# A change to a kernel

A Trainium2 kernel in raw Bass. Each change is traced through the code before it is run; then its result is given, and at the end why.

## The inputs

From the reference program:

~~~python
D_MODEL = 1024
BATCH = 1
SEQ = 2048
DEPTH = 1
DEC_BATCH = 8
DEC_SEQ = 1
PAST_LEN = 4096
PAGE_SIZE = 128
HEAD_DIM = 64
CONV_WIDTH = D_MODEL // 4
CONV_K = 3
FOX_WIDTH = D_MODEL // 2
FOX_HEADS = FOX_WIDTH // HEAD_DIM
MEM_WIDTH = D_MODEL // 4
MEM_HEADS = MEM_WIDTH // HEAD_DIM
MEM_LEN = 256
MIX_WIDTH = CONV_WIDTH + FOX_WIDTH + MEM_WIDTH
D_FF = -(-8 * D_MODEL // (3 * 256)) * 256
Q_BLOCK = 128
EPS = 1e-6
IN_SIZES = (CONV_WIDTH, CONV_WIDTH, CONV_WIDTH, FOX_WIDTH, FOX_WIDTH, FOX_WIDTH, FOX_HEADS, MEM_WIDTH)
IN_WIDTH = sum(IN_SIZES)
kernel_name = "hymba_conv_fox_memory_decode_step"
_drawn_inputs = setup_inputs
def setup_inputs(seed: int = 0) -> dict:
    key = jax.random.key(seed)
    ks = jax.random.split(key, 24)
    n_pages = PAST_LEN // PAGE_SIZE
    n_pool = (DEC_BATCH * n_pages * 5) // 4
    f32 = jnp.float32
    nrm = lambda k, shape, s=1.0: jax.random.normal(k, shape, f32) * s
    page_table = jax.random.permutation(ks[0], n_pool)[:DEC_BATCH * n_pages].reshape(DEC_BATCH, n_pages).astype(jnp.int32)
    return {
        "x_prompt": nrm(ks[1], (BATCH, SEQ, D_MODEL)),
        "x_sample": nrm(ks[2], (DEC_BATCH, DEC_SEQ, D_MODEL)),
        "mem_prompt": nrm(ks[3], (BATCH, MEM_LEN, D_MODEL)),
        "cache_k": nrm(ks[4], (DEPTH, n_pool, PAGE_SIZE, FOX_HEADS, HEAD_DIM)),
        "cache_v": nrm(ks[5], (DEPTH, n_pool, PAGE_SIZE, FOX_HEADS, HEAD_DIM)),
        "cache_logf": jax.nn.log_sigmoid(2.0 + nrm(ks[6], (DEPTH, n_pool, PAGE_SIZE, FOX_HEADS), 1.0)),
        "state_conv": nrm(ks[7], (DEPTH, DEC_BATCH, CONV_K - 1, CONV_WIDTH)),
        "cache_mem_k": nrm(ks[8], (DEPTH, DEC_BATCH, MEM_LEN, MEM_HEADS, HEAD_DIM)),
        "cache_mem_v": nrm(ks[9], (DEPTH, DEC_BATCH, MEM_LEN, MEM_HEADS, HEAD_DIM)),
        "page_table": page_table,
        "norm1_g": 1.0 + nrm(ks[10], (DEPTH, D_MODEL), 0.1),
        "w_in": nrm(ks[11], (DEPTH, D_MODEL, IN_WIDTH), D_MODEL ** -0.5),
        "b_f": 2.0 + nrm(ks[12], (DEPTH, FOX_HEADS), 0.5),
        "conv_w": nrm(ks[13], (DEPTH, CONV_K, CONV_WIDTH), CONV_K ** -0.5),
        "mem_norm_g": 1.0 + nrm(ks[14], (DEPTH, D_MODEL), 0.1),
        "w_mem_kv": nrm(ks[15], (DEPTH, D_MODEL, 2 * MEM_WIDTH), D_MODEL ** -0.5),
        "out_norm_g": 1.0 + nrm(ks[16], (DEPTH, MIX_WIDTH), 0.1),
        "w_out": nrm(ks[17], (DEPTH, MIX_WIDTH, D_MODEL), MIX_WIDTH ** -0.5),
        "norm2_g": 1.0 + nrm(ks[18], (DEPTH, D_MODEL), 0.1),
        "w_gate": nrm(ks[19], (DEPTH, D_MODEL, D_FF), D_MODEL ** -0.5),
        "w_up": nrm(ks[20], (DEPTH, D_MODEL, D_FF), D_MODEL ** -0.5),
        "w_down": nrm(ks[21], (DEPTH, D_FF, D_MODEL), D_FF ** -0.5),
        "final_norm_g": 1.0 + nrm(ks[22], (D_MODEL,), 0.1),
    }
def setup_inputs(seed=0):
    import zlib
    import numpy as np
    out = dict(_drawn_inputs(seed))
    spreads = {}
    factors = {}
    for name, (base, spread) in spreads.items():
        noise = np.random.default_rng([zlib.crc32(name.encode()), seed]).standard_normal(out[name].shape)
        drawn = base * np.exp(spread * noise) if base else spread * noise
        out[name] = __import__('jax').numpy.asarray(drawn.astype(out[name].dtype))
    for name, factor in factors.items():
        out[name] = (out[name] * factor).astype(out[name].dtype)
    return out
~~~

## The kernel

This version passes the check below. Parts that the changes do not touch are left out, as marked.

~~~python
import itertools
from collections import namedtuple
from contextlib import ExitStack, contextmanager
import concourse.bass as bass
from concourse import mybir
F32 = mybir.dt.float32
F32R = mybir.dt.float32r
I32 = mybir.dt.int32
U32 = mybir.dt.uint32
ALU = mybir.AluOpType
ACT = mybir.ActivationFunctionType
AX = mybir.AxisListType
# ... lines 13 to 15 left out
P = 128
D = 1024
# ... lines 18 to 20 left out
FW = 512
# ... lines 22 to 25 left out
DB = 8
PAGES = 32
D_FF = 2816
DT = D // P
# ... lines 30 to 32 left out
PAIRS = FT // 2
# ... lines 34 to 71 left out
    def sb(name, shape, dt=F32):
        return ctx.enter_context(nc.sbuf_tensor(own_name(name), shape, dt))
# ... lines 74 to 104 left out
def load_fox(eng, raw, head, sems):
    eng.dma_start(raw[:, :, 0, :], head.k.rearrange("(t p) d -> p t d", p=P)).then_inc(sems[1], 16)
    eng.dma_start(raw[:, :, 1, :], head.q.rearrange("(t p) d -> p t d", p=P)).then_inc(sems[0], 16)
# ... lines 108 to 115 left out
def project_all(nc, c, io, scratch, dec, shared, common, key_pages, last_page, first_head, y_first):
    W = 428
    NB = 6
    RAWS, SPLIT, XS, OUTS, KEYS = 3, 5, 5, 4, 4
# ... lines 120 to 210 left out
    with ExitStack() as ctx:
        sb, psum = alloc(ctx, nc)
        h_hi = (c.halves[:].rearrange("p (d t) -> p d t", d=DT // 2), sb("h_hi", [P, DT // 2, 8 * P], F32R))
        h_lo = sb("h_lo", [P, DT, 8 * P], F32R)
        at = RAWS * 2 * W
        raw = common[:, 0:at].rearrange("p (r n) -> p r n", r=RAWS)
# ... lines 217 to 229 left out
        head_of, before = sb("head_of", [P, FH]), sb("tile_before", [P, NT, FH])
# ... lines 231 to 263 left out
        with stage(nc, names) as (block, s):
# ... lines 265 to 291 left out
            def _(sp):
# ... lines 293 to 297 left out
                def load_item(item):
# ... lines 299 to 302 left out
                    sp.dma_start(shape(raw[:, item % RAWS, :], item), src).then_inc(w_load[item % RAWS], 16)
                def load_keys(g):
# ... lines 305 to 317 left out
                    if at % 8 == 0:
                        b = at // 8
                        sp.dma_start(q_row[:, b % 2, :], scratch.samp[b:b + 1, QCOL:QCOL + FW].to_broadcast([P, FW])).then_inc(q_in[b % 2], 16)
# ... lines 321 to 323 left out
                def store_sample(k):
                    b = FIRST[k]
                    sp.wait_ge(s.s_out, k + 1)
                    if b == NB - 1:
                        sp.dma_start(scratch.samp[:, b * W:FCOL], samp[0:DB, 0:GATE0]).then_inc(s.s_stored, 16)
                        sp.dma_start(scratch.samp[:, FCOL:PW], samp[0:DB, GATE0 + FH:W]).then_inc(s.s_stored, 16)
                    else:
                        sp.dma_start(scratch.samp[:, b * W:(b + 1) * W], samp[0:DB, :]).then_inc(s.s_kept if k < 2 else s.s_stored, 16)
# ... lines 332 to 345 left out
                for n in steps():
# ... lines 347 to 368 left out
                    if n == OWN_AT - 3:
                        sp.wait_ge(s.squared, UNITS)
                        sp.dma_start(own_rows[0:DB, :], scratch.samp[:, QCOL:QCOL + 2 * FW]).then_inc(s.own_in, 16)
# ... lines 372 to 453 left out
            def _(act):
# ... lines 455 to 462 left out
                def split_hi(item):
# ... lines 464 to 467 left out
                    act.activation(hi[:, item % SPLIT, 0:2 * w], raw[:, item % RAWS, 0:2 * w], ACT.Copy).then_inc(s.w_hi, 1)
                def turned_hi(u, half):
# ... lines 470 to 472 left out
                    if u == SAMPLE:
                        act.wait_ge(s.ready, 2)
                        act.activation(hs_d[:, :, 0, :], src[:, 0:DT * DB].rearrange("p (d t) -> p d t", d=DT), ACT.Copy).then_inc(s.h_hi, 1)
                    else:
                        cols = slice(h_slot(u) * P, (h_slot(u) + 1) * P)
                        act.activation(h_hi[half][:, :, cols], src.rearrange("p (d t) -> p d t", d=4), ACT.Copy).then_inc(s.h_hi, 1)
                def evacuate(n):
                    half, b, _, _, _ = step_of(n)
                    for k, t in enumerate(tiles_at(n)):
# ... lines 482 to 492 left out
                        act.activation(out[:, (e - 1) % OUTS, :], src[:, 0:W], ACT.Copy).then_inc(s.evac, 1)
                def store_group(n):
                    _, b, _, _, _ = step_of(n)
                    for k, t in enumerate(tiles_at(n)):
# ... lines 497 to 500 left out
                        if b == NB - 1:
                            act.dma_start(to[:, b * W:FCOL], src[:, 0:GATE0]).then_inc(sem, 16)
                            act.dma_start(to[:, FCOL:PW], src[:, GATE0 + FH:W]).then_inc(sem, 16)
                        else:
                            act.dma_start(to[:, b * W:(b + 1) * W], src[:]).then_inc(sem, 16)
                for n in steps():
# ... lines 507 to 521 left out
                    if k is not None:
# ... lines 523 to 525 left out
                        act.activation(rows[0:2 * DB, :], ps_s[0:2 * DB, 0:W], ACT.Copy).then_inc(s.s_row, 1)
                    k = sample_block(n - 2)
                    if k is not None:
# ... lines 529 to 533 left out
                        act.activation(samp[0:DB, :], ps_g[0:DB, 0:W], ACT.Copy).then_inc(s.s_out, 1)
# ... lines 535 to 570 left out
            def _(dve):
# ... lines 572 to 584 left out
                def turned_lo(u, half):
                    k = job_index[u, half]
                    src = ps_t[:, k % 2, :]
                    dve.wait_ge(s.h_hi, k + 1)
                    if u == SAMPLE:
                        dve.tensor_tensor(hs_d[:, :, 1, :], src[:, 0:DT * DB].rearrange("p (d t) -> p d t", d=DT), hs_d[:, :, 0, :].bitcast(F32),
                                          ALU.subtract).then_inc(s.h_lo, 1)
                    else:
                        cols = slice(h_slot(u) * P, (h_slot(u) + 1) * P)
                        dve.tensor_tensor(h_lo[:, 4 * half:4 * half + 4, cols], src.rearrange("p (d t) -> p d t", d=4),
                                          h_hi[half][:, :, cols].bitcast(F32), ALU.subtract).then_inc(s.h_lo, 1)
# ... lines 596 to 703 left out
            def _(pe):
                def turn(u, half):
                    k = job_index[u, half]
                    pe.wait_ge(s.normed, u + 1)
                    if k >= 2:
                        pe.wait_ge(s.h_lo, k - 1)
# ... lines 710 to 718 left out
                def sample_products(n, w_hi, w_lo):
                    _, b, _, j, _ = step_of(n)
                    k = FIRST.index(b)
                    if j == 0:
                        pe.wait_ge(s.h_lo, 1)
# ... lines 724 to 733 left out
                for n in steps():
# ... lines 735 to 743 left out
                    for k, (t, bank) in enumerate(zip(tiles_at(n), banks_at(n))):
                        u = MEM0 + t if half == 2 else TILE0 + t
                        if j in (0, 2):
                            pe.wait_ge(s.h_lo, job_index[u, j // 2] + 1)
# ... lines 748 to 764 left out
                    if k is not None:
# ... lines 766 to 768 left out
                        pe.matmul(ps_g[0:DB, 0:W], fold[0:2 * DB, :], rows[0:2 * DB, :], start=True, stop=True).then_inc(s.s_fold, 1)
                    if n == CUM_AT + 1:
                        pe.wait_ge(s.const_done, 1)
                        pe.wait_ge(s.scanned, 1)
                        pe.wait_ge(s.h_lo, job_index[TILE0 + 7, 1] + 1)
# ... lines 774 to 852 left out
def attend(nc, c, a, io, scratch, dec, key_of, cache, last_page, y_first, first_root):
# ... lines 854 to 863 left out
        for after, item in work:
# ... lines 865 to 920 left out
        part, at = row_cols(head, i)
# ... lines 922 to 946 left out
    with ExitStack() as ctx:
        sb, psum = alloc(ctx, nc)
# ... lines 949 to 954 left out
        with stage(nc, names) as (block, s):
# ... lines 956 to 990 left out
            def _(sp):
# ... lines 992 to 1036 left out
                for n in range(SLOTS_ALL):
# ... lines 1038 to 1073 left out
                    if n == fox_rows_at:
                        sp.wait_ge(stored[0], 16 * FH)
                        sp.dma_start(y_first[:, CW:CW + FW], scratch.fox[0:P, :]).then_inc(s.fox_ahead, 16)
                    if n == last_chunk + 6:
                        sp.wait_ge(stored[0], 16 * (FH + MH))
                        sp.dma_start(y_first[:, CW + FW:D], scratch.mem[0:P, :]).then_inc(s.mem_ahead, 16)
# ... lines 1080 to 1154 left out
            def _(pe):
# ... lines 1156 to 1159 left out
                def turn_in(item):
                    raw = raw_of(item.head, item.side)
# ... lines 1162 to 1238 left out
            def _(act):
                def first_square(m):
                    at, width = first_groups[m]
                    act.activation(a.probs[:, 0, 0, D + at:D + at + width], y_first[:, at:at + width], ACT.Square, accum_out=first_root[:, m:m + 1]).then_inc(s.first_squares, 1)
# ... lines 1243 to 1320 left out
                for m, (at, width) in enumerate(first_groups):
                    act.wait_ge(s.first_root, 1 if m < 2 else 2)
                    act.activation(y_first[:, at:at + width], y_first[:, at:at + width], ACT.Copy, scale=first_root[:, m:m + 1]).then_inc(s.first_normed, 1)
            @block.vector
            def _(dve):
                waited = set()
                def lows(piece):
# ... lines 1328 to 1346 left out
                    dve.tensor_tensor_reduce(probs(piece.head, i, piece.p0, piece.p1), ps_s[:, p % 2, 0:piece.p1 - piece.p0],
                                             a.neg_cum[:, piece.p0:piece.p1], -1.0, start, ALU.add, ALU.min, low).then_inc(s.min, 1)
# ... lines 1349 to 1393 left out
def combine(nc, c, io, scratch, dec, first, y_first, first_root, stock, lead):
    N = NT + 1
    SAMP = NT
    RAWS = 4
# ... lines 1398 to 1402 left out
    groups = [(0, CW), (CW, FW), (CW + FW, MW)]
# ... lines 1404 to 1409 left out
    def turned_columns(k):
        if k == SAMP:
            return [(COLUMNS[-1] + half * WIDTHS[-1] + PROMPT[-1], half * SHARE, (half + 1) * SHARE) for half in range(2)]
        split = min(max(STARTS[-1] + PROMPT[-1] - k * P, 0), P)
        return [(k * P + t0 + shift, t0, t1) for shift, t0, t1 in ((0, 0, split), (SHARE, split, P)) if t0 < t1]
    def turned_stores(k):
        return 16 * sum(len(turned_columns(j)) for j in range(k % 2, k + 1, 2))
    with ExitStack() as ctx:
        sb, psum = alloc(ctx, nc)
# ... lines 1419 to 1421 left out
        raw = first.rearrange("p a d n -> p (a d n)").rearrange("p (r n) -> p r n", r=RAWS)
        mem_v = raw.rearrange("p a (b t c) -> p (a b) t c", b=2, t=2)
# ... lines 1424 to 1428 left out
        h_first, base_first = first_operands(c.halves)
# ... lines 1430 to 1433 left out
        at = 0
        rows, at = stock[:, at:at + PW], at + PW
        own, at = stock[:, at:at + 4 * MW].rearrange("p (r i n) -> p r i n", r=2, i=2), at + 4 * MW
        state, at = stock[:, at:at + 3 * CW].rearrange("p (k n) -> p k n", k=3), at + 3 * CW
        weighted, at = stock[:, at:at + 3 * CW].rearrange("p (k n) -> p k n", k=3), at + 3 * CW
        own_head, at = stock[:, at:at + MW], at + MW
        pick = stock[:, at:at + DB * DB].rearrange("p (a b) -> p a b", a=DB)
        at = S1 * PART
        fox_rows, at = stock[:, at:at + FW], at + FW
        new_value, at = stock[:, at:at + FW], at + FW
        last, at = stock[:, at:at + 2 * CW], at + 2 * CW
        last_u, at = stock[:, at:at + CW], at + CW
        u = stock[:, at:at + 3 * CW].rearrange("p (k n) -> p k n", k=3)
        at = PARTS_END
        gate, at = stock[:, at:at + 2 * CW].rearrange("p (k n) -> p k n", k=2), at + 2 * CW
# ... lines 1449 to 1452 left out
        parts, combos = token_parts(stock), weight_combos(stock)
# ... lines 1454 to 1459 left out
        names = ("w_in0 w_in1 w_in2 w_in3 w_hi w_lo conv_w_in conv_in0 conv_in1 y_in0 y_in1 y_in2 x_in0 x_in1 x_in2 st0 st1 st2 "
                 "high_added low_out conv conv_step squared var rstd normed turned y_hi y_lo made res "
                 "ahead h_st0 h_st1 gain_t_in x_squared x_var x_rstd x_normed h_turned h_made s_in v_in own_step state_done zeroed picked summed all_sum inverted m_made masked added link s_conv s_row last_done s_stored tokens_in tok_step t_step lead_hi lead_lo")
        with stage(nc, names) as (block, s):
# ... lines 1464 to 1468 left out
            def raw_at(d):
                if d in IN_RESIDUAL:
                    return x[:, d - 3, :]
                return raw[:, d if d < RAWS else d - 6, :]
# ... lines 1473 to 1475 left out
            def _(sp):
                def tile(k):
# ... lines 1478 to 1486 left out
                    sp.dma_start(y[k % 3][:, CW:CW + FW], scratch.fox[row:row + P, :]).then_inc(y_in[k % 3], 16)
                    sp.dma_start(y[k % 3][:, CW + FW:D], scratch.mem[row:row + P, :]).then_inc(y_in[k % 3], 16)
# ... lines 1489 to 1507 left out
                def store(k):
                    sp.wait_ge(s.res, k + 1)
                    sp.dma_start(scratch.x1[k * P:k * P + rows_of(k), :], x[0:rows_of(k), k % 3, :]).then_inc(c.last_x if k == SAMP else stored[k % 3], 16)
                def store_turned(k):
                    sp.wait_ge(s.h_made, 2 * k + 2)
                    for at, t0, t1 in turned_columns(k):
                        sp.dma_start(scratch.h2t.rearrange("(d p) t -> p d t", p=P)[:, :, at:at + t1 - t0],
                                     h_out[:, k % 2, :, t0:t1]).then_inc(h_stored[k % 2] if k < N - 2 else c.last_h, 16)
# ... lines 1516 to 1537 left out
                for k in range(N):
# ... lines 1539 to 1549 left out
                    if k == FIRST + ROUNDS + 1:
                        sp.wait_ge(s.m_made, ROUNDS)
                        for g in range(2):
                            sp.dma_start(first[:, g], gate_up_weights(io, g)).then_inc(s.ahead, 16)
# ... lines 1554 to 1575 left out
            def _(pool):
                def token_sums(k):
                    if k == N - 2:
# ... lines 1579 to 1581 left out
                        pool.tensor_tensor(parts[:, S1], parts[:, S3], parts[:, A22], ALU.add).then_inc(s.tok_step, 1)
                    elif k == N - 1:
                        pool.wait_ge(s.tok_step, 1)
                        pool.tensor_tensor(parts[:, S2], parts[:, S1], parts[:, A11], ALU.subtract).then_inc(s.tok_step, 1)
                        pool.tensor_tensor(parts[:, S3], parts[:, A11], parts[:, S3], ALU.subtract)
                def ahead_combos(g, half):
                    b11, b12, b21, b22 = weight_blocks(first[:, g])
                    t = {name: (combos, combos_second)[g][:, SLOT[name]] for name in ("t1", "t2", "t3", "t4")}
                    if half == 0:
# ... lines 1591 to 1593 left out
                        pool.tensor_tensor(t["t1"], b12, b11, ALU.subtract).then_inc(s.t_step, 1)
                        pool.tensor_tensor(t["t3"], b22, b12, ALU.subtract)
                    else:
                        pool.wait_ge(s.t_step, 2 * g + 1)
                        pool.tensor_tensor(t["t2"], b22, t["t1"], ALU.subtract).then_inc(s.t_step, 1)
                        pool.wait_ge(s.t_step, 2 * g + 2)
                        pool.tensor_tensor(t["t4"], b21, t["t2"], ALU.subtract)
# ... lines 1601 to 1615 left out
                def root(k):
                    pool.wait_ge(s.squared, k)
                    for m, (_, width) in enumerate(groups):
                        scaled = pool.tensor_scalar(rstd[:, k, m:m + 1], ss[:, k, m:m + 1], 1.0 / width, EPS, ALU.mult, ALU.add)
# ... lines 1620 to 1656 left out
                pool.wait_ge(s.lead_lo, 1)
                pool.wait_ge(s.tok_step, 2)
                pool.tensor_tensor(parts[:, A11], parts[:, A12], parts[:, S2], ALU.subtract)
            @block.scalar
            def _(act):
# ... lines 1662 to 1669 left out
                def square(k):
# ... lines 1671 to 1678 left out
                    for m, (at, width) in enumerate(groups):
                        done = act.activation(junk[:, at:at + width], y[k % 3][:, at:at + width], ACT.Square, accum_out=ss[:, k, m:m + 1])
                    done.then_inc(s.squared, 1)
                def normalise(k):
# ... lines 1683 to 1685 left out
                    for m, (at, width) in enumerate(groups):
                        done = act.activation(yn[k % 2][:, at:at + width], y[k % 3][:, at:at + width], ACT.Copy, scale=rstd[:, k, m:m + 1])
# ... lines 1688 to 1712 left out
                for d in range(RAWS + 3, DT):
                    split_hi(d)
                for k in range(1, N):
                    turned_hi(k)
                    if k + 1 < N:
# ... lines 1718 to 1724 stand in the diff
                        normalise(k + 1)
                    square_x(k - 1)
                    normalise_x(k - 1)
                for e in range(2):
                    act.wait_ge(s.made, N - 1 + e + 1)
# ... lines 1730 to 1734 left out
            def _(dve):
# ... lines 1736 to 1804 left out
                def sample_fox():
                    link(dve.tensor_tensor(by_head(new_value[0:DB, :]), by_head(rows[0:DB, VCOL:VCOL + FW]),
# ... lines 1807 to 1815 left out
                def sample_row():
# ... lines 1817 to 1819 left out
                    dve.tensor_tensor(by_head(at[:, CW:CW + FW]), by_head(new_value[0:DB, :]), dec.r_fox[0:DB, :].unsqueeze(2).to_broadcast(heads), ALU.mult)
                    dve.wait_ge(s.added, ROUNDS)
                    dve.tensor_tensor(by_head(at[:, CW + FW:D]), by_head(ps_s[0:DB, 0, :]), dec.r_mem[0:DB, :].unsqueeze(2).to_broadcast([DB, MH, HD]),
# ... lines 1823 to 1829 left out
                for k in range(N):
# ... lines 1831 to 1841 left out
                        sample_inverse()
                    if k == 5:
                        sample_fox()
                    if FIRST < k <= FIRST + ROUNDS:
                        own_rows(k - FIRST - 1)
# ... lines 1847 to 1853 stand in the diff
                sample_residual()
            @block.tensor
            def _(pe):
                def turn(k):
                    rows = yn[k % 2] if k else y_first
# ... lines 1859 to 1945 left out
WIDTHS = (344, 344, 340)
# ... lines 1947 to 1949 left out
COLUMNS = (0, 688, 1376)
SHARE = DB // 2
PAIRED = SEQ // 2
HALVES = ("a11", "a12", "a21", "a22")
ORDER = ("b11", "t2", "t3", "t1", "b21", "t4", "b22")
# ... lines 1955 to 1960 stand in the diff
LAST_STORES = 16
LEAD = 9 * max(WIDTHS)
def second_combos(lead):
    return lead[:, D:D + 2 * DT * P].rearrange("p (c d n) -> p c d n", c=4, d=DT // 2)
# ... lines 1965 to 1977 stand in the diff
    rows, turned = stock[:, at:at + P], stock[:, at + P:at + P + DT * DB].rearrange("p (d t) -> p d t", d=DT)
    at += P + DT * DB
    return rows, turned, stock[:, at:at + DB], stock[:, at + DB:at + DB + 1]
def down_halves(halves, j, pair):
    at = 2 * j * P
# ... lines 1983 to 1985 left out
def load_tokens(sp, scratch, stock, sc, first_in, others_in):
    n, part = WIDTHS[sc], token_parts(stock)
    src = scratch.h2t.rearrange("(d p) t -> p d t", p=P)
    for dst, d, half in ((A11, 0, 0), (S3, 0, 1), (A22, DT // 2, 1), (A12, DT // 2, 0)):
        at = COLUMNS[sc] + half * n
        sp.dma_start(part[:, dst, :, 0:n], src[:, d:d + DT // 2, at:at + n]).then_inc(first_in if dst == A11 else others_in, 16)
# ... lines 1992 to 1998 left out
PASSES = ("m2", "m5", "m4", "m3", "m1", "m6", "m7")
# ... lines 2000 to 2006 left out
    at = PILE * BLK
# ... lines 2008 to 2012 left out
def last_results(stock):
    return stock[:, PARTS_END:PARTS_END + 7 * max(WIDTHS)].rearrange("p (a t) -> p a t", a=7)
def down_rows(w_down):
    return w_down.rearrange("(j a p) n -> p a j n", a=2, p=P)
def gate_up(nc, c, io, scratch, raw, stock, lead):
    SC, ITEMS, M = len(WIDTHS), 2 * PAIRS, len(ORDER)
    N = SC * ITEMS
    W = max(WIDTHS)
    H = DT // 2
# ... lines 2022 to 2034 stand in the diff
        last_out = last_results(stock)
        ps = psum("ps_gate_up", [P, 8, BLK])
        source_of = (A11, S2, S3, S1, A12, A22, S2)
        names = ("w_in0 w_in1 t_step t_made t_hi t_lo b_hi b_lo d_lo a11_in h_in s_step h_hi h_lo b_first done p1 u2 u3 u4 c22 c11 c21 c12 silu "
                 "quarter summed act stored sum_stored s_stored ahead t2_hi t2_lo tail_in tail_var tail_rooted root_out root_in tail_turned tail_step tail_out")
        with stage(nc, names) as (block, s):
            w_in = (s.w_in0, s.w_in1)
            def source(sc, m):
                return part[:, source_of[m] if sc or m < M - 1 else A11, :, 0:WIDTHS[sc]]
            def width(g):
                return WIDTHS[g // ITEMS]
# ... lines 2046 to 2050 left out
                return last_out[:, 0:3] if g == N - 1 else sil[:, 0:3]
            def stored_before(q):
                return 16 * sum(len(run_pieces(k // PAIRS)) for k in range(q))
            def all_but_sample(g):
                return PROMPT[g // ITEMS]
            def done(g, name):
# ... lines 2057 to 2062 stand in the diff
                return ap.rearrange("p m d n -> p (m d) n")
            def h_part(m, low, n):
                return h_rest[low][:, m - 1, :, 0:n] if m else h_first[:, low, :, 0:n]
            def operands(b, name):
                if b == 0 and name == "b11":
                    return base_first[:, 0], base_first[:, 1]
                at = SLOT[name] if name in SLOT else BASE[b][name]
                return w_hi[b][:, at], w_lo[b][:, at]
            def s_combo(eng, sc, name):
                n = WIDTHS[sc]
# ... lines 2073 to 2078 left out
                elif name == "s2":
                    eng.wait_ge(s.s_step, step + 1)
                    eng.tensor_tensor(x[S2], x[S1], x[A11], ALU.subtract).then_inc(s.s_step, 1)
                elif name == "s3":
                    eng.wait_ge(s.s_step, step + 2)
                    eng.tensor_tensor(x[S3], x[A11], x[S3], ALU.subtract).then_inc(s.s_step, 1)
                else:
                    eng.wait_ge(s.s_step, step + 3)
                    eng.wait_ge(s.h_lo, M * sc + 1)
                    eng.tensor_tensor(x[S2], x[A12], x[S2], ALU.subtract).then_inc(s.s_step, 1)
            @block.sync
            def _(sp):
                def weights(g):
# ... lines 2092 to 2096 left out
                    sp.dma_start(raw[:, g % 2], gate_up_weights(io, g)).then_inc(w_in[g % 2], 16)
                def tokens(sc):
                    sp.wait_ge(s.h_lo, M * sc - 1)
# ... lines 2100 to 2103 left out
                def down_ahead():
                    pile, acts, _ = down_buffers(stock)
                    sp.wait_ge(s.h_lo, M * SC - 1)
# ... lines 2107 to 2109 left out
                sp.wait_ge(c.last_x, 16)
# ... lines 2111 to 2113 left out
                for g in range(N):
# ... lines 2115 to 2121 left out
                    if g == 5:
                        sp.wait_ge(s.tail_step, 2)
                        h2t = scratch.h2t.rearrange("(d p) t -> p d t", p=P)
                        for half in range(2):
                            at = COLUMNS[-1] + half * WIDTHS[-1] + PROMPT[-1]
# ... lines 2127 to 2133 left out
                    if is_up(g) and g < N - 1:
# ... lines 2135 to 2142 left out
                        if g // ITEMS == SC - 1:
                            sp.dma_start(scratch.act_s[:, j].rearrange("p s (a t) -> p (s a) t", a=2),
                                         act_out[:, :, all_but_sample(g):width(g)]).then_inc(s.s_stored, 16)
# ... lines 2146 to 2150 left out
            def _(pool):
                def combos(g):
                    if g >= N:
                        return
                    b11, b12, b21, b22 = weight_blocks(raw[:, g % 2])
                    t = {name: combo[:, SLOT[name]] for name in ("t1", "t2", "t3", "t4")}
                    pool.wait_ge(w_in[g % 2], 16 * (g // 2))
                    pool.wait_ge(s.t_lo, g)
                    pool.tensor_tensor(t["t1"], b12, b11, ALU.subtract).then_inc(s.t_step, 1)
                    pool.tensor_tensor(t["t3"], b22, b12, ALU.subtract)
                    pool.wait_ge(s.t_step, 2 * g - 3)
                    pool.tensor_tensor(t["t2"], b22, t["t1"], ALU.subtract).then_inc(s.t_step, 1)
                    pool.wait_ge(s.t_step, 2 * g - 2)
                    pool.tensor_tensor(t["t4"], b21, t["t2"], ALU.subtract).then_inc(s.t_made, 1)
                def base_lo(g):
# ... lines 2166 to 2170 left out
                    b, hi, lo = raw[:, g % 2], w_hi[g % 2], w_lo[g % 2]
                    if g % 2:
                        at = BASE[1]["b11"]
                        pool.tensor_tensor(shape(lo[:, at:at + 2]), b[:, :, 0:P], shape(hi[:, at:at + 2]).bitcast(F32), ALU.subtract).then_inc(s.b_lo, 1)
                        return
                    at = BASE[0]["b21"]
                    pool.tensor_tensor(base_first[:, 1], b[:, 0:H, 0:P], base_first[:, 0].bitcast(F32), ALU.subtract)
                    pool.tensor_tensor(lo[:, at], b[:, H:DT, 0:P], hi[:, at].bitcast(F32), ALU.subtract).then_inc(s.b_lo, 1)
# ... lines 2179 to 2191 left out
            def _(act):
                def combos_hi(g):
                    if g >= N:
                        return
                    if g >= 2:
                        act.wait_ge(s.t_made, g - 1)
                        act.wait_ge(s.done, M * (g - 1))
# ... lines 2199 to 2204 left out
                def base_hi(g):
                    if g >= N:
                        return
                    if g >= 2:
                        act.wait_ge(w_in[g % 2], 16 * (g // 2))
                        act.wait_ge(s.done, M * (g - 1))
                    if g == 1:
                        act.wait_ge(c.last_x, 16)
                    hi, b, at, last = w_hi[g % 2], raw[:, g % 2], BASE[g % 2]["b21"], BASE[g % 2]["b22"]
                    if g % 2:
                        act.activation(shape(hi[:, at - 1:at + 1]), b[:, :, 0:P], ACT.Copy)
                    else:
                        if g:
                            act.activation(base_first[:, 0], b[:, 0:H, 0:P], ACT.Copy)
                        act.activation(hi[:, at], b[:, H:DT, 0:P], ACT.Copy)
                    act.activation(hi[:, last], b[:, H:DT, P:2 * P], ACT.Copy).then_inc(s.b_hi, 1)
                def tokens_hi(sc, m):
                    n = WIDTHS[sc]
# ... lines 2223 to 2230 left out
                    if sc >= 1:
                        act.wait_ge(s.done, M * (ITEMS * sc - 1) + m + 1)
                    act.activation(h_part(m, 0, n), source(sc, m), ACT.Copy).then_inc(s.h_hi, 1)
# ... lines 2234 to 2236 left out
                base_hi(0)
                for m in range(4, M):
                    tokens_hi(0, m)
                for g in range(N):
                    n, b = width(g), g % 2
# ... lines 2242 to 2250 stand in the diff
                        if g % ITEMS == ITEMS - 1 and g // ITEMS + 1 < SC:
                            for m in range(M):
                                tokens_hi(g // ITEMS + 1, m)
                        continue
                    act.wait_ge(s.c22, g + 1)
                    act.activation(sil[:, 3, 0:n], sil[:, 3, 0:n], ACT.Silu).then_inc(s.silu, 1)
                    act.wait_ge(s.c11, g + 1)
# ... lines 2258 to 2260 left out
                    act.wait_ge(s.c12, g + 1)
                    act.activation(sil[:, 2, 0:n], sil[:, 2, 0:n], ACT.Silu).then_inc(s.silu, 1)
            @block.vector
            def _(dve):
# ... lines 2265 to 2274 left out
                    dve.wait_ge(s.t_hi, g + 1)
                    dve.tensor_tensor(shape(w_lo[g % 2][:, 0:4]), shape(combos_second if g == 1 else combo), shape(w_hi[g % 2][:, 0:4]).bitcast(F32), ALU.subtract).then_inc(s.t_lo, 1)
                def base_lo(g):
                    if g >= N:
                        return
                    last, at = BASE[g % 2]["b22"], BASE[g % 2]["b21"]
                    dve.wait_ge(s.b_hi, g + 1)
                    if g == 0:
                        dve.tensor_tensor(w_lo[0][:, at], raw[:, 0, H:DT, 0:P], w_hi[0][:, at].bitcast(F32), ALU.subtract).then_inc(s.b_first, 1)
                        dve.wait_ge(c.last_x, 16)
                    dve.tensor_tensor(w_lo[g % 2][:, last], raw[:, g % 2, H:DT, P:2 * P], w_hi[g % 2][:, last].bitcast(F32), ALU.subtract).then_inc(s.d_lo, 1)
                def tokens_lo(sc, m):
                    n = WIDTHS[sc]
                    dve.wait_ge(s.h_hi, M * sc + m)
                    dve.tensor_tensor(h_part(m, 1, n), source(sc, m), h_part(m, 0, n).bitcast(F32), ALU.subtract).then_inc(s.h_lo, 1)
                def quarter(g, name, base, which, read):
                    n, b, q = width(g), g % 2, g // 2
                    dst = (out_of(g) if is_up(g) else sil)[:, which, 0:n]
                    dve.wait_ge(s.done, done(g, name))
                    dve.tensor_tensor(dst, base, product(g, name), ALU.add).then_inc(read, 1)
                    if is_up(g):
                        dve.wait_ge(read, g + 1)
                        dve.wait_ge(s.silu, 4 * q + {3: 1, 0: 2, 1: 3, 2: 4}[which])
                        dve.tensor_tensor(dst, dst, sil[:, which, 0:n], ALU.mult).then_inc(s.quarter, 1)
                def act_sums(g, which):
                    n, kept, q = width(g), all_but_sample(g), g // 2
                    a11, a21, a12, a22 = [out_of(g)[:, k, 0:n] for k in range(4)]
                    one, two, five = [sums_of(g)[:, k, 0:n] for k in range(3)]
                    dve.wait_ge(s.quarter, 4 * q + {0: 2, 1: 3, 2: 4}[which])
# ... lines 2304 to 2313 left out
                def sample_turned():
                    by_row = product_bank(1, "t3")[:, BLK - DB * DT:].rearrange("p (t d) -> p d t", t=DB)
# ... lines 2316 to 2325 left out
                for m in range(4, M):
                    tokens_lo(0, m)
                for g in range(N):
                    n, b, q = width(g), g % 2, g // 2
                    turn = g // ITEMS + 1 if g % ITEMS == ITEMS - 1 and g // ITEMS + 1 < SC else 0
                    dve.wait_ge(s.p1, g + 1)
# ... lines 2332 to 2338 stand in the diff
                    dve.wait_ge(s.done, done(g, "t3"))
                    if g == 1:
                        sample_turned()
# ... lines 2342 to 2348 stand in the diff
                    if is_up(g):
                        dve.wait_ge(s.stored, stored_before(q))
# ... lines 2351 to 2362 stand in the diff
                        tokens_lo(turn, 2)
                    quarter(g, "t4", u3[:, 0:n], 1, s.c21)
                    if is_up(g):
                        act_sums(g, 1)
# ... lines 2367 to 2373 stand in the diff
                        for m in range(4, M):
                            tokens_lo(turn, m)
                    if g == 2:
                        sample_scaled()
            @block.tensor
            def _(pe):
                for g in range(N):
                    sc, i, n, b, q = g // ITEMS, g % ITEMS, width(g), g % 2, g // 2
# ... lines 2382 to 2386 left out
                    for m, name in enumerate(ORDER):
                        if g == 0 and m in (1, 2):
                            pe.wait_ge(s.t2_lo if m == 1 else s.t_lo, 1)
                        if g == 0 and name == "b21":
                            pe.wait_ge(s.b_first, 1)
                        if g == 0 and name == "b22":
                            pe.wait_ge(s.d_lo, 1)
                        if g == 1 and name == "t2":
                            pe.wait_ge(s.t_lo, 2)
                        if g == 1 and name == "b22":
                            pe.wait_ge(s.d_lo, 2)
                        if i == 0 and (sc or m):
                            pe.wait_ge(s.h_lo, M * sc + m)
                        if g == 1 and name == "t3":
                            pe.wait_ge(s.tail_in, 16)
                            pe.transpose(product_bank(g, name)[:, BLK - DB * DT:], tail_x[0:DB * DT, :], c.ident[0:DB * DT, 0:DB * DT]).then_inc(s.tail_turned, 1)
                        if m == 0 and g >= 2:
                            pe.wait_ge(s.c12, g - 1)
                        if m >= 1:
                            pe.wait_ge((s.p1, s.u2, s.u3, s.u4, s.c11, s.c21)[m - 1], g)
                        acc = product(g, name)
                        all_hi, all_lo = operands(b, name)
                        h_hi, h_lo = h_part(m, 0, n), h_part(m, 1, n)
                        for d in range(H):
                            a_hi, a_lo = all_hi[:, d, :], all_lo[:, d, :]
                            pe.matmul(acc, a_hi, h_hi[:, d, :], start=d == 0, stop=False)
                            pe.matmul(acc, a_hi, h_lo[:, d, :], start=False, stop=False)
                            mm = pe.matmul(acc, a_lo, h_hi[:, d, :], start=False, stop=d == H - 1)
                        mm.then_inc(s.done, 1)
def down(nc, c, io, scratch, common, stock):
    MS, TILES, SLOTS_W, STAGES, BANKS = len(PASSES), PAIRED // P, 14, 3, 5
    N, J = MS * TILES, PAIRS
# ... lines 2419 to 2424 left out
    PAIR = 2 * DB
# ... lines 2426 to 2432 left out
    with ExitStack() as ctx:
        sb, psum = alloc(ctx, nc)
# ... lines 2435 to 2444 left out
        at = PARTS_END + 7 * max(WIDTHS)
        rows = stock[:, at:at + BLK]
        ps = psum("ps_down", [P, 8, BLK])
        parts = samp[:, 0:3 * J * PAIR].rearrange("p (s j h t) -> p s j h t", s=3, j=J, h=2)
# ... lines 2449 to 2452 left out
        with stage(nc, names) as (block, s):
# ... lines 2454 to 2493 left out
            def _(sp):
# ... lines 2495 to 2514 left out
                def act_tile(n):
# ... lines 2516 to 2518 left out
                    if n == BASES[-1] // P:
                        sp.wait_ge(c.last_act, 16 * len(run_pieces(len(WIDTHS) - 1)))
# ... lines 2521 to 2530 left out
                def last_act():
                    run, j = len(WIDTHS) - 1, J - 1
                    last = last_results(stock)
                    sp.dma_start(scratch.act_s[:, j].rearrange("p s (a t) -> p (s a) t", a=2),
                                 last[:, 3:7, PROMPT[run]:WIDTHS[run]]).then_inc(c.last_act_s, 16)
# ... lines 2536 to 2606 left out
            def _(act):
# ... lines 2608 to 2638 left out
                for n in range(N):
# ... lines 2640 to 2642 left out
                    if n == 1:
                        act.wait_ge(s.s_sum, 1)
                        act.wait_ge(s.zeroed, 1)
                        for k in range(3):
                            done = act.activation(parts[:, k, :, 0, :], samp_raw[:, :, k], ACT.Copy)
# ... lines 2648 to 2672 left out
            def _(dve):
# ... lines 2674 to 2704 left out
                for n in range(N):
# ... lines 2706 to 2711 left out
                    if n == 1:
                        dve.wait_ge(s.s_hi, 1)
                        for k in range(3):
                            done = dve.tensor_tensor(parts[:, k, :, 1, :], samp_raw[:, :, k], parts[:, k, :, 0, :].bitcast(F32), ALU.subtract)
# ... lines 2716 to 2737 left out
            def _(pe):
                def sample_products(m, j):
# ... lines 2740 to 2742 left out
                    first, end = PASSES[m] in ("m2", "m5") and j == 0, PASSES[m] in ("m4", "m3") and j == J - 1
# ... lines 2744 to 2750 left out
                for n in range(N):
# ... lines 2752 to 2754 left out
                    for j in range(J):
                        first, end, slot = j == 0, j == J - 1, (m * J + j) % SLOTS_W
# ... lines 2757 to 2777 left out
def decoder_step(nc, io):
# ... lines 2779 to 2786 left out
    with ExitStack() as whole:
        sb, _ = alloc(whole, nc)
        ident, line = sb("ident", [P, P]), sb("constants", [P, 2 * DT])
        minus_half, ones, gain_t = line[:, 0:1], line[:, 1:2], line[:, DT:2 * DT]
        common, stock = sb("common", [P, 4 * D]), sb("stock", [P, 12 * FW + 5 * D])
        first = common[:].rearrange("p (a d n) -> p a d n", a=2, d=DT)
# ... lines 2793 to 2800 left out
        c = group(halves=halves, gain_t=gain_t, ident=ident, minus_half=minus_half, ident_r=early_sb("ident_r", [P, P], F32R), causal_r=early_sb("causal_r", [P, P], F32R),
# ... lines 2802 to 2807 left out
                  last_h=whole.enter_context(nc.semaphore("last_h")), last_x=whole.enter_context(nc.semaphore("last_x")),
# ... lines 2809 to 2881 left out
~~~

## The check

Each version is built for the chip and then run in the instruction-level simulator with its race detector on. The run must end, and the outputs must be finite and agree with the reference within bounds. A version can fail by a data race, a semaphore race, a deadlock, NaN or inf, wrong values, a read of memory that it has not written, or a refusal by the build. The simulator fills memory that was never written with NaN and refuses most reads of bytes that still belong to an earlier tile.

## Change 1, to the kernel above

~~~diff
--- before.py
+++ after.py
@@ -1718,7 +1718,7 @@
                         square(k + 1)
                     else:
                         act.wait_ge(s.tokens_in, 64)
-                        act.activation(h_first[:, 0], parts[:, A11, :, 0:WIDTHS[0]], ACT.Copy).then_inc(s.lead_hi, 1)
+                        act.activation(h_first[:, 0, :, 0:WIDTHS[0]], parts[:, A11, :, 0:WIDTHS[0]], ACT.Copy).then_inc(s.lead_hi, 1)
                         act.wait_ge(s.ahead, 32)
                         act.activation(base_first[:, 0], weight_blocks(first[:, 0])[0], ACT.Copy).then_inc(s.lead_hi, 1)
                     if k + 1 < N:
@@ -1847,7 +1847,7 @@
                     if k == SAMP - 4:
                         sample_row()
                 dve.wait_ge(s.lead_hi, 1)
-                dve.tensor_tensor(h_first[:, 1], parts[:, A11, :, 0:WIDTHS[0]], h_first[:, 0].bitcast(F32), ALU.subtract).then_inc(s.lead_lo, 1)
+                dve.tensor_tensor(h_first[:, 1, :, 0:WIDTHS[0]], parts[:, A11, :, 0:WIDTHS[0]], h_first[:, 0, :, 0:WIDTHS[0]].bitcast(F32), ALU.subtract).then_inc(s.lead_lo, 1)
                 dve.wait_ge(s.lead_hi, 2)
                 dve.tensor_tensor(base_first[:, 1], weight_blocks(first[:, 0])[0], base_first[:, 0].bitcast(F32), ALU.subtract)
                 turned_x(N - 2)
@@ -1955,6 +1955,7 @@
 SLOT = {"t2": 0, "t3": 1, "t1": 2, "t4": 3}
 BASE = ({"b21": 4, "b22": 5}, {"b11": 4, "b21": 5, "b22": 6})
 TOKENS = SEQ + DB
+PITCH = 352
 PART = DT // 2 * max(WIDTHS)
 PARTS_END = 6 * PART
 A11, A12, S3, A22, S1, S2 = range(6)
@@ -1965,13 +1966,13 @@
 def token_parts(stock):
     return stock[:, 0:PARTS_END].rearrange("p (i d t) -> p i d t", i=6, d=DT // 2)
 def first_operands(halves):
-    h, n = DT // 2, WIDTHS[0]
+    h, n = DT // 2, PITCH
     both = halves[:].rearrange("p (s x) -> p s x", s=2)
     tokens = both[:, :, 0:h * n].rearrange("p s (d t) -> p s d t", d=h)
     base = both[:, :, h * n:h * n + h * P].rearrange("p s (d n) -> p s d n", d=h)
     return tokens, base
 def sample_halves(halves):
-    at = DT // 2 * (WIDTHS[0] + P)
+    at = DT // 2 * (PITCH + P)
     return halves[:, at:at + 2 * DT * DB]
 def sample_tail(stock):
     at = PARTS_END + 2 * DT * P
@@ -2022,13 +2023,15 @@
     with ExitStack() as ctx:
         sb, psum = alloc(ctx, nc)
         h_first, base_first = first_operands(c.halves)
-        h_rest = sb("h_hi", [P, M - 1, H, W], F32R), sb("h_lo", [P, M - 1, H, W], F32R)
+        sb("line", [P, DB])
+        h_rest = sb("h_hi", [P, M - 1, H, PITCH], F32R), sb("h_lo", [P, M - 1, H, PITCH], F32R)
         tail_x, tail_h, tail_root, tail_squares = sample_tail(stock)
-        first = stock[:, 12 * FW + 5 * D - 2 * W:12 * FW + 5 * D].rearrange("p (b t) -> p b t", b=2)
+        at = 12 * FW + 5 * D
+        u2, p1 = stock[:, at - 2 * W:at - W], stock[:, at - W:at]
         part, combo = token_parts(stock), weight_combos(stock)
         w0_hi, w0_lo = sb("w0_hi", [P, M - 1, H, P], F32R), sb("w0_lo", [P, M - 1, H, P], F32R)
         w_hi, w_lo = (w0_hi, sb("w1_hi", [P, M, H, P], F32R)), (w0_lo, sb("w1_lo", [P, M, H, P], F32R))
-        u2 = sb("u2", [P, 2, W])
+        u2_last = raw[:, 0].rearrange("p d n -> p (d n)")[:, 0:W]
         act_out, sil = [lead[:, 4 * k * W:4 * (k + 1) * W].rearrange("p (a t) -> p a t", a=4) for k in range(2)]
         u3 = lead[:, 8 * W:9 * W]
         combos_second = second_combos(lead)
@@ -2057,6 +2060,8 @@
                 return M * g + ORDER.index(name) + 1
             def product_bank(g, name):
                 return ps[:, (M * g + ORDER.index(name)) % 8, :]
+            def second(g):
+                return (u2_last if g == N - 1 else u2)[:, 0:width(g)]
             def product(g, name):
                 return product_bank(g, name)[:, 0:width(g)]
             def shape(ap):
@@ -2242,9 +2247,9 @@
                     if g + 1 < N:
                         base_hi(g + 1)
                     act.wait_ge(s.done, done(g, "b11"))
-                    if g >= 2:
-                        act.wait_ge(s.c11, g - 1)
-                    act.activation(first[:, b, 0:n], product(g, "b11"), ACT.Copy).then_inc(s.p1, 1)
+                    if g >= 1:
+                        act.wait_ge(s.c11, g)
+                    act.activation(p1[:, 0:n], product(g, "b11"), ACT.Copy).then_inc(s.p1, 1)
                     if g + 1 < N:
                         combos_hi(g + 1)
                     if is_up(g):
@@ -2332,7 +2337,7 @@
                     dve.wait_ge(s.done, done(g, "t2"))
                     if g == 0:
                         dve.wait_ge(c.last_h, LAST_STORES)
-                    dve.tensor_tensor(u2[:, b, 0:n], product(g, "t2"), first[:, b, 0:n], ALU.add).then_inc(s.u2, 1)
+                    dve.tensor_tensor(second(g), product(g, "t2"), p1[:, 0:n], ALU.add).then_inc(s.u2, 1)
                     if g + 1 < N:
                         combos_lo(g + 1)
                         base_lo(g + 1)
@@ -2342,7 +2347,7 @@
                     dve.wait_ge(s.u2, g + 1)
                     if g == 0:
                         dve.wait_ge(s.t_lo, 2)
-                    dve.tensor_tensor(u3[:, 0:n], u2[:, b, 0:n], product(g, "t3"), ALU.add).then_inc(s.u3, 1)
+                    dve.tensor_tensor(u3[:, 0:n], second(g), product(g, "t3"), ALU.add).then_inc(s.u3, 1)
                     if turn:
                         tokens_lo(turn, 0)
                     dve.wait_ge(s.u3, g + 1)
@@ -2351,12 +2356,12 @@
                         if g // ITEMS == SC - 1:
                             dve.wait_ge(s.s_stored, 16 * (q - (SC - 1) * PAIRS))
                     quarter(g, "t1", u3[:, 0:n], 3, s.c22)
-                    dve.tensor_tensor(u2[:, b, 0:n], u2[:, b, 0:n], product(g, "t1"), ALU.add).then_inc(s.u4, 1)
+                    dve.tensor_tensor(second(g), second(g), product(g, "t1"), ALU.add).then_inc(s.u4, 1)
                     if turn:
                         tokens_lo(turn, 1)
                     if not is_up(g):
                         dve.wait_ge(s.sum_stored, stored_before(q))
-                    quarter(g, "b21", first[:, b, 0:n], 0, s.c11)
+                    quarter(g, "b21", p1[:, 0:n], 0, s.c11)
                     if is_up(g):
                         act_sums(g, 0)
                     if turn:
@@ -2367,7 +2372,7 @@
                     if turn:
                         tokens_lo(turn, 3)
                     dve.wait_ge(s.u4, g + 1)
-                    quarter(g, "b22", u2[:, b, 0:n], 2, s.c12)
+                    quarter(g, "b22", second(g), 2, s.c12)
                     if is_up(g):
                         act_sums(g, 2)
                     if turn:
~~~

### Trace

1. The hunks, in order.
- `combine`, ACT: the copy into `h_first[:, 0]` is sliced to `0:WIDTHS[0]`; `lead_hi` unchanged.
- `combine`, DVE: the same slicing of `h_first[:, 1]` and `h_first[:, 0]`; `lead_lo`.
- New constant `PITCH = 352`.
- `first_operands` and `sample_halves`: row pitch 344 becomes 352; offsets inside `halves` move.
- `gate_up` allocation: new `sb("line", [P, DB])`; `h_rest` pitch 352; `first` (two slots in `stock`) becomes single `u2` and `p1` in `stock`; the `u2` tensor goes; `u2_last` aliases `raw[:, 0]`.
- New helper `second(g)`.
- ACT: the copy goes to `p1`; the wait becomes `s.c11 >= g`.
- DVE, five lines: `u2[:, b]` becomes `second(g)`, `first[:, b]` becomes `p1`.

2. Numbers. DT = 8, H = 4, W = 344, M = 7, SC = 3. FT is left out; D_FF/P = 22 gives PAIRS = 11, ITEMS = 22, N = 66. The last trip is g = 65, with n = 340 and b = 1; `g % 2` odd matches the `is_up(g) and g < N - 1` test.

3. Do the operands fit in `halves`? `project_all` views it as `[P, DT // 2, 8 * P]`, matching `h_hi`, so 4096 columns, 2048 per side `s`. Tokens take 0..1408, base 1408..1920. `sample_halves` starts at 4·480 = 1920 with length 2·8·8 = 128 and ends at 2048. Side 1 starts at 2048, so the ranges touch without overlap. All three offsets come from `PITCH`, and both phases call `first_operands`.

4. Are the pad columns 344..352 read? `h_part` returns `[..., 0:n]` for both `h_rest` and `h_first`; the two `combine` lines now slice 0:344 on output and inputs, shapes [P, 4, 344] alike. The matmuls take `h_hi[:, d, :]` of the sliced view. The pad stays unread. The operand is SBUF F32R as before, with a later-dimension step of 352 elements inside the row.

5. Space. Per partition `h_rest` grows by 2·6·4·8·4 = 1536 bytes and `line` adds 32. The `u2` tensor of 2·344·4 = 2752 bytes goes. Net −1184 bytes. `own_name(name)` wraps the name `line`; its body is left out, but `h_hi` is already allocated under it in two phases. `line` is never read.

6. Positions in `stock`. at = 6144 + 5120 = 11264; `u2` is 10576..10920 and `p1` 10920..11264, the old `first[:, 0]` and `first[:, 1]`. PARTS_END = 6·1376 = 8256. `last_out` spans 8256..10664, overlapping `u2` in 10576..10664, which is row 6 (10320..10664). `sample_tail` starts at 8256 + 2048 = 10304: rows to 10432, turned to 10496, then 9 columns to 10505, below 10576.

7. Does the last trip collide with `last_out`? At g = 65 `last_out[:, 0:3]` holds the sums and rows 3..7 the quarters, as `last_act` reads `last[:, 3:7]`. Row 6 is quarter `which = 3`, written by `quarter(g, "t1", u3, 3, s.c22)`, columns 10320..10660. `second(65)` returns `u2_last`, so `u2` is dead on that trip. Its last use is `quarter(64, "b22", second(g), 2, s.c12)` on DVE. Between that read and the row 6 write stand the DVE writes of `second(65)` and `u3` with `dve.wait_ge(s.u2, 66)` and `dve.wait_ge(s.u3, 66)`. The Trainium skill, "PSUM — Partial Sum Buffer", states that the VectorE queue is strict FIFO. `p1` lies above 10664 and is untouched.

8. First writes at g = 0: who owned these bytes in `combine`? Formerly ACT wrote 10576.. at g = 0 and 10920.. at g = 1. Now ACT writes 10920.. at g = 0 after `s.done >= 1`, and DVE writes 10576.. after `s.p1 >= 1`, later than the old writer, plus `c.last_h`. So `u2` is covered. For `p1`: the printed `combine` offsets are `gate` from 8256 to 8768 and others below; lines 1449 to 1452 are left out. Lines 2242 to 2246 show `base_hi(g + 1)` before the copy, and `base_hi(1)` holds `act.wait_ge(c.last_x, 16)`. The g = 0 copy therefore follows the store of the last residual, the same wait that preceded the old g = 0 copy. `c.last_h` is not awaited by ACT, but its DMA reads `h_out`, whose place is left out; the DVE wait on it guarded the old `u2` tensor, a fresh allocation, which suggests `h_out` is a phase-local tensor rather than `stock`.

9. That guard raises a question: with `u2` gone and `line` added, which tensors now lie over `h_out`? `h_rest` starts 32 bytes later and `w0_hi` 1568 bytes later; the end moves down by 1184. `w1_lo` formerly ended where `u2` began, and now ends 1568 bytes into the old `u2` range. Its last slot, 6 = `b22` of b = 1, 2048 bytes, is written by DVE `base_lo(1)`, placed after the `c.last_h` wait in trip 0. That write is ordered. The other tensors shift by 1568 bytes over `combine`'s allocations, which are left out; `base_hi(1)` and `base_lo(0)` carry `c.last_x`. The printed lines show no uncovered write.

10. Single `p1`, write after read. Readers in trip g are the `u2` add and `quarter(g, "b21", p1, 0, s.c11)`, whose first instruction increments `c11` once per trip. ACT at g = 1 waits `c11 >= 1`, at g = 30 `c11 >= 30`, at g = 65 `c11 >= 65`: the previous trip's last reader. DVE reads after `dve.wait_ge(s.p1, g + 1)`. Both directions are ordered.

11. Can the tighter wait deadlock? `c11` of trip g − 1 needs `done(g-1, "b21")`, `s.p1 >= g`, and on even trips `sum_stored`. `h_lo` at a turn: g = 21 DVE runs `tokens_lo(1, 0..1)` before `c11`, needing ACT `tokens_hi` of trip 21, which precede ACT's trip 22 wait. `combos_hi(g + 1)` follows the copy in trip g; DVE's `combos_lo(g + 1)` lies in trip g, after `c11` of g − 1. On odd trips `silu` comes from the prior even trip; ACT on even trips already waits `s.c11, g + 1`. No cycle forms.

12. Single `u2` across trips. The read in `quarter(g, "b22")` is followed on DVE by the write in trip g + 1. That write waits `done(g+1, "t2")`, which does not imply `c12 >= g + 1`, since PE waits `c12` only to g at m = 0. On odd trips `dve.wait_ge(read, g + 1)` closes it. On even trips it is a same-engine write after read in FIFO order; the warning in "VectorE: DVE Perf Modes" concerns read after write, and says the next op starts after the pipe drains. Reads after writes keep `s.u2` and `s.u4`.

13. `u2_last` over `raw[:, 0]`, columns 0..340: d = 0 whole, d = 1 up to 84, so `b11` and `b12` of g = 64. Readers: Pool `combos(64)`, Pool `base_lo(64)`, ACT `base_hi(64)`. The write follows `done(65, "t2")`, so all matmuls of trip 64 finished; matmuls complete in order, as the PSUM page states. Those matmuls consumed the results of these readers through PE waits in left-out lines 2382 to 2386. The weights are plain F32, as is the sum.

14. Does `ahead` or `down` load into `common` early? `down_ahead` uses `down_buffers(stock)` after `s.h_lo >= 20`; its extent is left out, and both `stock` slots were live there before. No `weights(66)` exists.

15. Weighing. No printed line gives a certain fault. The open risks are the shifted allocations over `combine`'s late stores and the even-trip reuse of `u2`. The riskiest new access is the write into `u2_last`, closed by `dve.wait_ge(s.done, done(g, "t2"))`; `p1` is closed by `act.wait_ge(s.c11, g)`. The forecast is a pass, with a data race as the next likeliest outcome.

Verdict before the run: it passes the check (chance of passing: 66 in 100).

### Result

The version failed with a data race.

~~~text
RaceCondition: Single-core race (core 0)
WRITE(w0_lo_96) without proper synchronization with prior op READ(x_res_76) that updates last_x to 16, but this WRITE only waited on last_x >= 0. The prior op is SDMA packets on HWDGE queue of SP (qSPDynamicHW) engines 0,1,2,3,4,5,6,7 (#933 on engine 0).
Prior Instruction I-21850 :  SP DMACopy wait:S[res]>=17 out=[dt.float32@x1_set+2097152:[[1024, 8], [1, 1024]]] in=[dt.float32@x_res_76_set+1024:[[3072, 8], [1, 1024]]] queue=qSPDynamicHW mode=Copy oob_is_err=True cce_op=AluOpType.bypass single_packet=False ant_dge_precooked=True  update:S[last_x]+=16
Current Instruction I-26344 : DVE TensorTensor wait:S[b_hi]>=1 out=[dt.float32r@w0_lo_96_set+2048:[[3072, 128], [1, 512]]] in=[dt.float32@common_3_set+1024:[[4096, 128], [256, 4], [1, 128]], dt.float32@w0_hi_95_set+2048:[[3072, 128], [1, 512]]] op=AluOpType.subtract  update:S[b_first]++1
~~~

## Trying a fix

The message pairs SP's last residual store, which reads 8 rows of `x_res_76` from element 1024 (`x[0:rows_of(k), k % 3, :]`, k = 16, slot 1), with DVE's `b_first` write of `w0_lo_96` from element 2048, slot 4, `b21`. In `base_lo(0)` that write comes before `dve.wait_ge(c.last_x, 16)`; only the `b22` write follows the wait. `PITCH` in `h_rest` and the new `line` move `w0_lo` up 1536 + 32 = 1568 bytes, so slot 4 now likely reaches x slot 1. Step 9 credited `base_lo(0)` with a wait that comes too late. The repair must put the full count of 16 before the first write; swapping the two lines does so and keeps the layout. `base_hi(1)` already waits first.

~~~diff
--- before.py
+++ after.py
@@ -2286,6 +2286,6 @@
                     dve.wait_ge(s.b_hi, g + 1)
                     if g == 0:
+                        dve.wait_ge(c.last_x, 16)
                         dve.tensor_tensor(w_lo[0][:, at], raw[:, 0, H:DT, 0:P], w_hi[0][:, at].bitcast(F32), ALU.subtract).then_inc(s.b_first, 1)
-                        dve.wait_ge(c.last_x, 16)
                     dve.tensor_tensor(w_lo[g % 2][:, last], raw[:, g % 2, H:DT, P:2 * P], w_hi[g % 2][:, last].bitcast(F32), ALU.subtract).then_inc(s.d_lo, 1)
                 def tokens_lo(sc, m):
~~~

Both DVE writes of `base_lo(0)` now follow the completed store. No count or byte changes, and `last_x` depends only on work in `combine`, so the wait brings no cycle; PE merely receives `b_first` after it. The remaining risk is another shifted tensor over a late `last_h` store, such as `w1_hi` written by ACT, which waits only for `last_x`, or an overlap in left-out allocations. A pass is the likelier outcome. Chance of passing: 77 in 100.

The patched version passed the check.

The run bears out that the full `last_x` count before the slot 4 write is what was missing; the patched version was not run on a chip. The patch cures the fault, keeps change 1 whole, and gives up only the overlap of that write with the residual store. ACT could instead wait in `base_hi(0)`, since DVE waits for its `b_hi`, but would be held too. How far `w0_lo` reaches over `x` rests on left-out lines.

## Why change 1 failed

The rule: an engine may rewrite bytes that a DMA reads only once that DMA is known to be complete, here by the full count of its semaphore, waited for by that engine or by one whose later signal it waits for.

The same lines stand in the passing kernel, with `dve.wait_ge(c.last_x, 16)` between the writes of slot 4 and slot 5. Slot 4 was protected by its address alone; of `w0_lo`, likely only slot 5 overlapped the residual. The addresses are not printed.

A chip is exposed too (not run): the Trainium skill, "DMA: Bandwidth & Descriptors", names the completion semaphore as a kernel's ordering for a DMA, so a late store could carry weight bytes into the sample rows of `scratch.x1`.

The trace in hindsight. Step 9 asked the right question and counted the shift, then took the presence of the wait in `base_lo(0)` as cover without checking its position. Its figure of 1568 bytes for the other tensors holds for the `w` tensors only: `h_hi` starts 32 bytes later and `h_lo` 800. A wait set between the writes of adjacent slots 4 and 5, each 2048 bytes, likely marks an address boundary, and a shift of 1568 bytes would carry slot 4 across it. The exact place of `x` is left out, but the uncovered write was printed. Step 15 listed the shifted allocations as an open risk yet called the write into `u2_last` the riskiest new access.

Step 12 cites the drain without the same page's remark that an op that is not held starts earlier. It also missed that the even-trip reuse of `u2` does not rest on queue order alone: on even trips ACT runs `act.wait_ge(s.c12, g + 1)` before the copy of trip g + 1 that raises `s.p1`, and DVE waits on `s.p1` before it writes `second(g)`. Step 15 was therefore wrong to list this reuse as an open risk.

To carry over. When a change adds, removes or resizes an SBUF tensor in a phase that reuses the previous phase's space while its last stores are in flight, list the writes into each later tensor that may overlap the bytes those stores read and check that a wait on the store's semaphore stands before each such write, on its own engine or on one whose later signal it waits for, and not merely in the same function. A wait placed between writes to two adjacent slots likely depends on the old addresses.
